# A change to a kernel

A Trainium2 kernel in Tile for eight cores. Each change is traced through the code before it is run; then its result is given, and at the end why.

## The inputs

From the reference program:

~~~python
D_MODEL = 1024
BATCH = 1
SEQ = 1024
DEPTH = 1
CHUNK = 64
N_MIXERS = 3
RMS_EPS = 1e-6
POOL_WINDOWS = (2, 4, 8, 16)
POOL_GROUPS = 4
POOL_GROUP_DIM = D_MODEL // POOL_GROUPS
GDN_HEADS = 8
GDN_HEAD_DIM = D_MODEL // GDN_HEADS
GDN_CONV = 4
FOX_HEADS = 8
FOX_HEAD_DIM = D_MODEL // FOX_HEADS
FOX_BLOCK = 128
MOE_GROUPS = 4
MOE_EXPERTS_PER_GROUP = 4
MOE_EXPERTS = MOE_GROUPS * MOE_EXPERTS_PER_GROUP
MOE_TOP_K = 2
MOE_D_FF = D_MODEL // 2
kernel_name = "hybrid_pool_gdn_fox_hmoe"
~~~

The reference program's inputs, by name, type and shape, before any split over the cores:

~~~text
x: bfloat16 [1, 1024, 1024]
norm_mix_g: bfloat16 [1, 1024]
norm_ffn_g: bfloat16 [1, 1024]
pool_w_in: bfloat16 [1, 1024, 1024]
pool_w_grp: bfloat16 [1, 4, 256, 256]
pool_scale: bfloat16 [1, 1024]
gdn_w_in: bfloat16 [0, 1024, 4112]
gdn_conv_w: bfloat16 [0, 4, 3072]
gdn_a_log: bfloat16 [0, 8]
gdn_dt_bias: bfloat16 [0, 8]
gdn_norm_g: bfloat16 [0, 128]
gdn_w_out: bfloat16 [0, 1024, 1024]
fox_w_in: bfloat16 [0, 1024, 4104]
fox_b_f: bfloat16 [0, 8]
fox_q_norm_g: bfloat16 [0, 128]
fox_k_norm_g: bfloat16 [0, 128]
fox_w_out: bfloat16 [0, 1024, 1024]
moe_w_group: bfloat16 [1, 1024, 4]
moe_b_group: bfloat16 [1, 4]
moe_w_router: bfloat16 [1, 1024, 16]
moe_b_router: bfloat16 [1, 16]
moe_w_gate: bfloat16 [1, 16, 1024, 512]
moe_w_up: bfloat16 [1, 16, 1024, 512]
moe_w_down: bfloat16 [1, 16, 512, 1024]
~~~

## The kernel

This version passes the check below.

~~~python
import ml_dtypes
import numpy as np
from contextlib import ExitStack
import concourse.bass as bass
import concourse.tile as tile
from concourse import mybir
from concourse.masks import make_identity
from concourse.replica_groups import CoreAddress, get_dma_mask_from_physical, logical_to_physical_core_id
F32 = mybir.dt.float32
BF16 = mybir.dt.bfloat16
U32 = mybir.dt.uint32
I32 = mybir.dt.int32
ACT = mybir.ActivationFunctionType
ALU = mybir.AluOpType
AX = mybir.AxisListType
ENG = mybir.EngineType
CAP = 32
QCOL = ((0, 256), (256, 512), (512, 768), (768, 1024))
NQ = len(QCOL)
EPS = 1e-6
WINDOWS = (2, 4, 8, 16)
def input_shard_spec():
    ax = ("core_a", "core_b", "hbm")
    return {
        "moe_w_gate": (None, ax, None, None),
        "moe_w_up": (None, ax, None, None),
        "moe_w_down": (None, ax, None, None),
    }
BW = 128 + 16 + 16
def pool_tables():
    t = np.zeros((2, 128, 4, BW), np.float64)
    for v in range(2):
        for g, w in enumerate(WINDOWS):
            for i in range(128):
                n = min(i + 1, w) if v == 0 else w
                for r in range(max(0, i - w + 1), i + 1):
                    t[v, r, g, i] += 1.0 / n
                t[v, i, g, i] -= 1.0
            if v:
                for row in range(128):
                    for i in range(16):
                        if row % 16 - 16 > i - w:
                            t[v, row, g, 128 + i] = 1.0 / w
    b = t.astype(ml_dtypes.bfloat16)
    b[:, :, :, 144:160] = (t[:, :, :, 0:16] - b[:, :, :, 0:16].astype(np.float64)).astype(ml_dtypes.bfloat16)
    return b.reshape(2, 128, 4 * BW)
def kernel(tc, ins, outs):
    nc = tc.nc
    V, S, G, T, SP = nc.vector, nc.scalar, nc.gpsimd, nc.tensor, nc.sync
    x, out = ins["x"], outs[0]
    out2 = out[0] if len(out.shape) == 3 else out
    with ExitStack() as es:
        cst = es.enter_context(tc.sbuf_pool(name="cst", bufs=1))
        wrk = es.enter_context(tc.sbuf_pool(name="wrk", bufs=2))
        psp = es.enter_context(tc.psum_pool(name="psp", bufs=3))
        psx = es.enter_context(tc.psum_pool(name="psx", bufs=1))
        def sb(shape, dt, name):
            return cst.tile(shape, dt, name=name)
        def ps(shape, dt=F32):
            return psp.tile(shape, dt, name="ps", tag="ps")
        pas = [psx.tile([128, 2, 8, CAP], F32, name=f"pa{i}") for i in range(2)]
        prb = psx.tile([128, 512], F32, name="pr")
        pr, prl = prb[:, 0:20], prb[:, 0:40]
        pcs = [psx.tile([128, 512], F32, name=f"pc{i}") for i in range(2)]
        es.enter_context(tc.manual_schedule())
        xs = sb([128, 1024], BF16, "xs")
        xh = sb([16, 1024], BF16, "xh")
        win = [sb([128, 8, 256], BF16, f"win{g}") for g in range(4)]
        wgrp = sb([128, 4, 2, 256], BF16, "wgrp")
        win_v = ins["pool_w_in"][0].rearrange("(p k) c -> p k c", k=8)
        bt = sb([128, 4, BW], BF16, "bt")
        bt_d = nc.inline_tensor(pool_tables(), name="pool_tab")
        g1u = sb([128, 8], BF16, "g1u")
        scb = sb([128, 1024], BF16, "scb")
        wown = sb([128, 1024], BF16, "wown")
        wq = sb([128, 256], BF16, "wq")
        vec = sb([128, 2, 8], BF16, "vec")
        wra = sb([128, 8, 4], BF16, "wra")
        wrb = sb([128, 8, 16], BF16, "wrb")
        bias = sb([128, 20], BF16, "bias")
        wg = [sb([128, 8, 512], BF16, f"wg{j}") for j in range(2)]
        wu = [sb([128, 8, 512], BF16, f"wu{j}") for j in range(2)]
        wd = [sb([128, 4, 1024], BF16, f"wd{j}") for j in range(2)]
        def load_win(g, k0=0, k1=8, eng=SP):
            return eng.dma_start(out=win[g][:, k0:k1], in_=win_v[:, k0:k1, g * 256:(g + 1) * 256])
        def load_up(t, nm, j, eng, g0=0, g1=4):
            return eng.dma_start(out=t[:].rearrange("p (g e) c -> p g (e c)", g=4)[:, g0:g1],
                                 in_=ins[nm][0, j].rearrange("(g p e) c -> p g (e c)", g=4, p=128)[:, g0:g1])
        def load_dn(j, eng, c0=0, c1=1024):
            return eng.dma_start(out=wd[j][:, :, c0:c1], in_=ins["moe_w_down"][0, j].rearrange("(f p) c -> p f c", p=128)[:, :, c0:c1])
        gpe = "(g p e) -> p g e"
        S.dma_start(out=g1u[:], in_=ins["norm_mix_g"][0].rearrange("(p k) -> p k", k=8))
        S.dma_start(out=vec[:, 0].rearrange("p (g e) -> p g e", g=4), in_=ins["norm_ffn_g"][0].rearrange(gpe, g=4, p=128))
        S.dma_start(out=vec[:, 1].rearrange("p (g e) -> p g e", g=4), in_=ins["pool_scale"][0].rearrange(gpe, g=4, p=128))
        pid = SP.partition_id()
        SP.dma_start(out=xs[:], in_=x[0, bass.ds(pid * 128, 128), :])
        SP.dma_start(out=xh[:], in_=x[0, bass.ds(((pid + 7) % 8) * 128 + 112, 16), :])
        SP.dma_start(out=wq[:], in_=ins["pool_w_grp"][0].rearrange("g (p e) c -> g e p c", e=2)[
            bass.ds(pid // 2, 1), bass.ds(pid % 2, 1)].rearrange("g e p c -> (g e p) c"))
        load_win(3, 0, 4)
        load_win(3, 4, 8)
        load_win(1)
        SP.dma_start(out=wown[:], in_=ins["pool_w_in"][0].rearrange("(p k) c -> k p c", k=8)[bass.ds(pid, 1)].rearrange("k p c -> (k p) c"))
        SP.dma_start(out=bt[:].rearrange("p g c -> p (g c)"), in_=bt_d[bass.ds((pid + 7) // 8, 1)].rearrange("v p c -> (v p) c"))
        load_win(2)
        def hold(dmas, name, reason):
            for d in dmas:
                tc.add_manual_dep(d.ins, name, mybir.DependencyInfo(
                    mybir.DependencyClass.Sync, mybir.DependencyReason.DATA), reason=reason)
        onesb = sb([128, 128], BF16, "onesb")
        V.memset(onesb[:], 1.0)
        wtile = sb([128, 512], BF16, "wtile")
        V.memset(wtile[:], 0.0)
        V.memset(scb[:], 0.0)
        S.dma_start(out=scb[0:128:32], in_=ins["pool_scale"][0:1, :].broadcast_to([4, 1024]))
        epst = sb([128, 1], F32, "epst")
        V.memset(epst[:], EPS)
        onef = sb([16, 128], F32, "onef")
        V.memset(onef[:], 1.0)
        for t in pas:
            V.memset(t[:], 0.0)
        warm = sb([128, 2], F32, "warm")
        S.activation(out=warm[:, 0:1], in_=epst[:], func=ACT.Sqrt)
        def dummy(n, bank=None):
            for _ in range(n):
                pw = ps([128, 512])[:] if bank is None else bank[:].rearrange("p i r c -> p (i r c)")
                T.matmul(pw, lhsT=wtile[:, 0:128], rhs=wtile[:], start=True, stop=True)
        dummy(7)
        idb = sb([128, 128], BF16, "idb")
        G.affine_select(out=idb[:], in_=onesb[:], pattern=[[1, 128]], compare_op=ALU.is_equal,
                        fill=0.0, base=0, channel_multiplier=-1)
        rep = sb([16, 8, 16], F32, "rep")
        G.affine_select(out=rep[:], in_=onef[:].rearrange("p (a b) -> p a b", a=8), pattern=[[0, 8], [1, 16]],
                        compare_op=ALU.is_equal, fill=0.0, base=0, channel_multiplier=-1)
        G.dma_start(out=wrb[:].rearrange("p (g e) c -> p g (e c)", g=4), in_=ins["moe_w_router"][0].rearrange("(g p e) c -> p g (e c)", g=4, p=128))
        G.dma_start(out=wra[:].rearrange("p (g e) c -> p g (e c)", g=4), in_=ins["moe_w_group"][0].rearrange("(g p e) c -> p g (e c)", g=4, p=128))
        gpid = nc.gpsimd.partition_id()
        lg = sb([128, 24], F32, "lg")
        V.memset(lg[:, 0:4], -3.0e38)
        xr = [sb([128, 8, 8, CAP], BF16, f"xr{j}") for j in range(2)]
        yr0 = [sb([128, 2, 512], BF16, f"yr0{b}") for b in range(2)]
        yr1 = [sb([128, 2, c1 - c0], BF16, f"yr1{q}") for q, (c0, c1) in enumerate(QCOL)]
        og = [sb([128, 8, c1 - c0], BF16, f"og{q}") for q, (c0, c1) in enumerate(QCOL)]
        cr = sb([16, 8, 2], F32, "cr")
        vr = sb([128, 8, 80], BF16, "vr")
        qr = sb([128, 4, 2, 2, 20], BF16, "qr")
        ca = sb([16, 8, 16], F32, "ca")
        g1f = sb([128, 8], F32, "g1f")
        V.tensor_copy(g1f[:], g1u[:])
        pm = [ps([128, 4, 128], BF16) for _ in range(2)]
        for k in range(8):
            T.transpose(pm[k // 4][:, k % 4, :], xs[:, k::8], idb[:])
        ph = ps([128, 8, 16], BF16)
        for k in range(8):
            T.transpose(ph[:, k, :], xh[:, k::8], idb[0:16, 0:16])
        wqT = sb([128, 2, 128], BF16, "wqT")
        def q_tr():
            pt = pcs[0][:, 0:128].bitcast(BF16).rearrange("p (e c) -> p e c", e=2)
            for et in range(2):
                T.transpose(pt[:, et], wq[:, et::2], idb[:])
            S.copy(wqT[:], pt)
        ss = sb([128, 2], F32, "ss")
        junk = sb([128, 1024], BF16, "junk")
        S.activation(out=junk[:], in_=xs[:], func=ACT.Square, accum_out=ss[:, 0:1])
        q_tr()
        xhi = [sb([128, 4, 128], BF16, f"xhi{i}") for i in range(2)]
        xlo = [sb([128, 4, 128], BF16, f"xlo{i}") for i in range(2)]
        xgh = sb([128, 8, 16], F32, "xgh")
        xhl = sb([128, 8, 32], BF16, "xhl")
        rs1 = sb([128, 2], F32, "rs1")
        xg = [sb([128, 4, 128], F32, f"xg{i}") for i in range(2)]
        g1b = [g1f[:, 4 * i:4 * i + 4].unsqueeze(2).broadcast_to([128, 4, 128]) for i in range(2)]
        V.tensor_tensor(out=xhi[0][:], in0=pm[0][:], in1=g1b[0], op=ALU.mult)
        V.tensor_tensor(out=xg[1][:], in0=pm[1][:], in1=g1b[1], op=ALU.mult)
        V.tensor_tensor(out=xgh[:], in0=ph[:], in1=g1f[:].unsqueeze(2).broadcast_to([128, 8, 16]), op=ALU.mult)
        V.tensor_tensor(out=xg[0][:], in0=pm[0][:], in1=g1b[0], op=ALU.mult)
        S.copy(xhi[1][:], xg[1][:])
        S.copy(xhl[:, :, 0:16], xgh[:])
        V.tensor_tensor(out=xhl[:, :, 16:32], in0=xgh[:], in1=xhl[:, :, 0:16], op=ALU.subtract)
        S.activation(out=rs1[:, 0:1], in_=ss[:, 0:1], func=ACT.Sqrt, bias=epst[:], scale=1.0 / 1024)
        V.reciprocal(out=rs1[:, 0:1], in_=rs1[:, 0:1])
        S.activation(out=junk[0:16], in_=xh[:], func=ACT.Square, accum_out=ss[0:16, 1:2])
        prs = prb[:, 300:301]
        xT = sb([128, 8, 128], BF16, "xT")
        def rstd_halo():
            T.matmul(prs, lhsT=rep[:].rearrange("p a b -> p (a b)"), rhs=ss[0:16, 1:2], start=True, stop=True)
            S.activation(out=rs1[:, 1:2], in_=prs, func=ACT.Sqrt, bias=epst[:], scale=1.0 / 1024)
            V.reciprocal(out=rs1[:, 1:2], in_=rs1[:, 1:2])
        def all_rows():
            V.stream_shuffle(scb[:].bitcast(F32), scb[:].bitcast(F32), [0] * 32)
        def x_mm(g):
            T.matmul(pcs[g // 2][:, g % 2 * 256:g % 2 * 256 + 256], lhsT=idb[:], rhs=xs[:, g * 256:(g + 1) * 256], start=True, stop=False)
        def x_lo():
            for i in range(2):
                G.tensor_tensor(out=xlo[i][:], in0=xg[i][:], in1=xhi[i][:], op=ALU.subtract)
        uh = sb([128, 4, 256], BF16, "uh")
        ul = sb([128, 4, 256], BF16, "ul")
        hh = sb([128, 4, 256], BF16, "hh")
        hl = sb([128, 4, 256], BF16, "hl")
        zh = sb([128, 4, 2, 128], BF16, "zh")
        zl = sb([128, 4, 2, 128], BF16, "zl")
        ssq = sb([128, 4], F32, "ssq")
        wgs = sb([128, 4, 2, 256], BF16, "wgs")
        def u_mm(g):
            pu = pas[(3, 1, 2, 0).index(g) % 2][:].rearrange("p i r c -> p (i r c)")[:, 0:256]
            pv = ps([128, 256])[:] if g != 1 else prb[:, 0:256]
            def own():
                for k in range(8):
                    T.matmul(pu, lhsT=xhi[k // 4][:, k % 4], rhs=win[g][:, k], start=(k == 0), stop=(k == 7))
                    if g == 3 and k == 3:
                        q_mm()
                        x_tr()
            def halo():
                for s in range(2):
                    for j in range(4):
                        T.matmul(pv[32 * j:32 * j + 32], lhsT=xhl[:, 4 * s + j], rhs=win[g][:, 4 * s + j],
                                 start=(s == 0), stop=(s == 1))
            def ev(i, p, a, b):
                S.activation(out=a[:, g], in_=p, func=ACT.Copy, scale=rs1[:, i:i + 1])
                V.scalar_tensor_tensor(out=b[:, g], in0=p, scalar=rs1[:, i:i + 1], in1=a[:, g],
                                       op0=ALU.mult, op1=ALU.subtract)
            if g % 2:
                own()
                halo()
                ev(0, pu, uh, ul)
                if g == 3:
                    yield
                    rstd_halo()
                ev(1, pv, hh, hl)
            else:
                halo()
                if g == 2:
                    yield
                own()
                ev(1, pv, hh, hl)
                if g == 0:
                    yield
                ev(0, pu, uh, ul)
        def z_mm(g, meanwhile=None):
            pz = ps([128, 2, 128])
            for ct in range(2):
                T.matmul(pz[:, ct], lhsT=uh[:, g, ct::2], rhs=bt[:, g, 0:128], start=(ct == 0), stop=False)
            for ct in range(2):
                T.matmul(pz[:, ct, 0:16], lhsT=hh[:, g, ct::2], rhs=bt[:, g, 128:144], start=False, stop=False)
                T.matmul(pz[:, ct, 0:16], lhsT=hl[:, g, ct::2], rhs=bt[:, g, 128:144], start=False, stop=False)
                if g:
                    T.matmul(pz[:, ct, 0:16], lhsT=uh[:, g, ct::2], rhs=bt[:, g, 144:160], start=False, stop=False)
            for ct in range(2):
                T.matmul(pz[:, ct], lhsT=ul[:, g, ct::2], rhs=bt[:, g, 0:128], start=False, stop=(ct == 1))
            if meanwhile:
                meanwhile()
            S.copy(zh[:, g], pz[:])
            V.tensor_tensor(out=zl[:, g], in0=pz[:], in1=zh[:, g], op=ALU.subtract)
        def y_mm(g):
            c = slice(g * 256, (g + 1) * 256)
            py = pcs[g // 2][:, g % 2 * 256:g % 2 * 256 + 256]
            for ct in range(2):
                T.matmul(py, lhsT=zh[:, g, ct, :], rhs=wgs[:, g, ct, :], start=False, stop=(ct == 1))
            S.activation(out=junk[:, c], in_=py, func=ACT.Square, accum_out=ssq[:, g:g + 1])
        def y_logits(g):
            for ct in range(2):
                T.matmul(prl, lhsT=zh[:, g, ct, :], rhs=qr[:, g, ct].rearrange("p h n -> p (h n)"), start=False, stop=False)
                T.matmul(pr, lhsT=zl[:, g, ct, :], rhs=qh[:, g, ct, :], start=False, stop=(g == 0 and ct == 1))
        vf = sb([128, 2, 8], F32, "vf")
        wf = sb([128, 8, 20], F32, "wf")
        whl = sb([128, 8, 2, 20], BF16, "whl")
        wh, wl = whl[:, :, 0, :], whl[:, :, 1, :]
        qf = sb([128, 2, 20], F32, "qf")
        qhl = sb([128, 2, 2, 20], BF16, "qhl")
        q32 = sb([128, 20], F32, "q32")
        qs = sb([128, 2, 20], BF16, "qs")
        qh, ql = qr[:, :, :, 0, :], qr[:, :, :, 1, :]
        def q_prep():
            k = bass.ds(gpid // 2 * 2, 2)
            G.tensor_copy(vf[:], vec[:])
            G.tensor_tensor(out=vf[:, 1, :], in0=vf[:, 0, :], in1=vf[:, 1, :], op=ALU.mult)
            vb = vf[:, 1, k].unsqueeze(2)
            G.tensor_tensor(out=qf[:, :, 0:4], in0=wra[:, k], in1=vb.broadcast_to([128, 2, 4]), op=ALU.mult)
            G.tensor_tensor(out=qf[:, :, 4:20], in0=wrb[:, k], in1=vb.broadcast_to([128, 2, 16]), op=ALU.mult)
            G.tensor_copy(qhl[:, :, 0], qf[:])
            G.tensor_tensor(out=qhl[:, :, 1], in0=qf[:], in1=qhl[:, :, 0], op=ALU.subtract)
        def q_mm():
            pq = pcs[1][:, 0:40]
            for et in range(2):
                T.matmul(pq, lhsT=wqT[:, et], rhs=qhl[:, et], start=(et == 0), stop=(et == 1))
            V.tensor_reduce(out=q32[:], in_=pq.rearrange("p (h n) -> p n h", h=2), axis=AX.X, op=ALU.add)
            V.tensor_copy(qs[:, 0], q32[:])
            d = V.tensor_tensor(out=qs[:, 1], in0=q32[:], in1=qs[:, 0], op=ALU.subtract)
            hold((load_win(0), SP.dma_start(out=wgrp[:], in_=ins["pool_w_grp"][0].rearrange("g (p e) c -> p g e c", e=2))),
                 d.ins.name, "Q goes first")
        def q_send():
            cc.remote_dma_broadcast_einops(qr[:].rearrange("p g c h n -> p (g c) (h n)"), qs[:].rearrange("p h n -> p (h n)"),
                                           remote_sem=sems[SL + 2], repeat="R p f -> S p R f")
            cc.wait_inc(sems[SL + 2], 16, acquire=[qr[:]])
        def pool_prep():
            vb = vf[:, 0, :].unsqueeze(2)
            G.tensor_tensor(out=wf[:, :, 0:4], in0=wra[:], in1=vb.broadcast_to([128, 8, 4]), op=ALU.mult)
            G.tensor_tensor(out=wf[:, :, 4:20], in0=wrb[:], in1=vb.broadcast_to([128, 8, 16]), op=ALU.mult)
            G.tensor_copy(wh, wf[:])
            G.tensor_tensor(out=wl, in0=wf[:], in1=wh, op=ALU.subtract)
        def scale_w(eng, *gs):
            for g in gs:
                eng.tensor_tensor(out=wgs[:, g], in0=wgrp[:, g],
                                in1=scb[:, g * 256:(g + 1) * 256].unsqueeze(1).broadcast_to([128, 2, 256]), op=ALU.mult)
        woT = sb([128, 4, 2, 128], BF16, "woT")
        vs = sb([128, 80], BF16, "vs")
        sv = sb([128, 4, 20], BF16, "sv")
        def v_tr():
            pt = ps([128, 4, 2, 128], BF16)
            for g in range(4):
                for ct in range(2):
                    T.transpose(pt[:, g, ct, :], wown[:, g * 256 + ct:(g + 1) * 256:2], idb[:])
            S.copy(woT[:], pt[:])
        def v_mm():
            pv = ps([128, 4, 20])
            for g in range(4):
                for ct in range(2):
                    T.matmul(pv[:, g, :], lhsT=woT[:, g, ct, :], rhs=qh[:, g, ct, :], start=(ct == 0), stop=(ct == 1))
            d = V.tensor_copy(vs[:].rearrange("p (g c) -> p g c", g=4), pv[:])
            cc.remote_dma_broadcast_einops(vr[:], vs[:], remote_sem=sems[4], repeat="R p f -> S p R f")
            cc.wait_inc(sems[4], 16, acquire=[vr[:]])
            hold((load_up(wg[0], "moe_w_gate", 0, SP), load_up(wu[0], "moe_w_up", 0, SP), load_up(wg[1], "moe_w_gate", 1, SP, 0, 3)),
                 d.ins.name, "V goes first")
        def x_lo_logits():
            pv = ps([128, 4, 20])
            for k in range(8):
                T.matmul(pv[:], lhsT=xlo[k // 4][:, k % 4], rhs=vr[:, k, :], start=(k == 0), stop=(k == 7))
            V.tensor_scalar(out=sv[:], in0=pv[:], scalar1=rs1[:, 0:1], scalar2=None, op0=ALU.mult)
        def pool_lo():
            for g in range(4):
                T.matmul(pr, lhsT=bt[:, g, 0:128], rhs=sv[:, g, :], start=False, stop=False)
        def x_tr():
            px = ps([128, 8, 128], BF16)
            for k in range(8):
                T.transpose(px[:, k, :], xs[:, k // 2 * 256 + k % 2:k // 2 * 256 + 256:2], idb[:])
            V.tensor_copy(xT[:], px[:])
        def prx():
            for k in range(8):
                T.matmul(prl, lhsT=xT[:, k], rhs=whl[:, k].rearrange("p h n -> p (h n)"), start=(k == 0), stop=False)
        ec = es.enter_context(ExitStack())
        cc = ec.enter_context(tc.collective(
            replica_groups=[list(range(8))],
            shared_outs=[t[:] for t in (*xr, *yr0, *yr1, *og, cr, ca, vr, qr)],
            sems=5 + 2 + NQ + 11 + 3))
        sems = cc.sems
        SB, SY, SG, SL = 5, 7, 7 + NQ, 18 + NQ
        q_prep()
        u3 = u_mm(3)
        next(u3)
        x_mm(3)
        x_mm(1)
        next(u3, None)
        pool_prep()
        G.dma_start(out=bias[:, 0:4], in_=ins["moe_b_group"][0:1, :].broadcast_to([128, 4]))
        G.dma_start(out=bias[:, 4:20], in_=ins["moe_b_router"][0:1, :].broadcast_to([128, 16]))
        q_send()
        upt = sb([128, 128], BF16, "upt")
        G.affine_select(out=upt[:], in_=onesb[:], pattern=[[1, 128]], compare_op=ALU.is_gt,
                        fill=0.0, base=0, channel_multiplier=-1)
        G.affine_select(out=upt[:], in_=upt[:], pattern=[[1, 128]], compare_op=ALU.not_equal,
                        fill=-128.0, base=0, channel_multiplier=-1)
        io16 = sb([128, 16], F32, "io16")
        G.iota(io16[:], pattern=[[1, 16]], base=0, channel_multiplier=0, allow_small_or_imprecise_dtypes=True)
        io2 = sb([128, 2, CAP], BF16, "io2")
        G.iota(io2[:, 0], pattern=[[-1, CAP]], base=CAP - 1 - 128, channel_multiplier=0, allow_small_or_imprecise_dtypes=True)
        G.iota(io2[:, 1], pattern=[[1, CAP]], base=-128, channel_multiplier=0, allow_small_or_imprecise_dtypes=True)
        iosl = sb([128, CAP], BF16, "iosl")
        x_lo()
        list(u_mm(1))
        v_tr()
        all_rows()
        z_mm(3)
        prx()
        u2 = u_mm(2)
        next(u2)
        v_mm()
        next(u2, None)
        z_mm(1)
        G.tensor_copy(iosl[:].unsqueeze(1), io2[:, bass.ds(gpid // 4, 1)])
        scale_w(G, 1)
        u0 = u_mm(0)
        next(u0)
        scale_w(V, 3, 2)
        next(u0, None)
        z_mm(2)
        scale_w(V, 0)
        y_mm(3)
        x_lo_logits()
        y_mm(1)
        z_mm(0)
        x_mm(2)
        y_mm(2)
        x_mm(0)
        y_mm(0)
        for g in (3, 1, 2):
            y_logits(g)
        pool_lo()
        y_logits(0)
        k1 = T.alloc_register("k1")
        T.reg_mov(k1, 1)
        st = sb([128, 16], F32, "st")
        V.reduce_sum(out=st[:, 0:1], in_=ssq[:, 1:4], axis=AX.X)
        V.tensor_scalar(out=st[:, 1:2], in0=st[:, 0:1], scalar1=1.0 / 1024, scalar2=EPS, op0=ALU.mult, op1=ALU.add)
        lsum = sb([128, 20], F32, "lsum")
        V.tensor_reduce(out=lsum[:], in_=prl.rearrange("p (h n) -> p n h", h=2), axis=AX.X, op=ALU.add)
        rms = sb([128, 1], F32, "rms")
        rs2 = sb([128, 1], F32, "rs2")
        S.activation(out=rms[:], in_=ssq[:, 0:1], func=ACT.Sqrt, bias=st[:, 1:2], scale=1.0 / 1024)
        dummy(7)
        V.scalar_tensor_tensor(out=lg[:, 4:24], in0=bias[:], scalar=rms[:], in1=lsum[:], op0=ALU.mult, op1=ALU.add)
        V.reciprocal(out=rs2[:], in_=rms[:])
        hn = sb([128, 1024], BF16, "hn")
        for b in range(2):
            S.activation(out=hn[:, b * 512:(b + 1) * 512], in_=pcs[b][:], func=ACT.Copy, scale=rs2[:])
        gm = sb([128, 8], F32, "gm")
        gi = sb([128, 8], U32, "gi")
        V.max(out=gm[:], in_=lg[:, 0:8])
        V.max_index(out=gi[:], in_max=gm[:], in_values=lg[:, 0:8])
        ne = sb([128, 4], F32, "ne")
        V.tensor_tensor(out=ne[:], in0=gi[:, 0:1].broadcast_to([128, 4]), in1=io16[:, 4:8], op=ALU.not_equal)
        el = sb([128, 16], F32, "el")
        V.scalar_tensor_tensor(out=el[:].rearrange("p (a b) -> p a b", a=4), in0=ne[:].unsqueeze(2).broadcast_to([128, 4, 4]),
                               scalar=-1.0e30, in1=lg[:, 8:24].rearrange("p (a b) -> p a b", a=4), op0=ALU.mult, op1=ALU.add)
        em = sb([128, 8], F32, "em")
        ei = sb([128, 8], U32, "ei")
        V.max(out=em[:], in_=el[:])
        V.max_index(out=ei[:], in_max=em[:], in_values=el[:])
        oh = sb([128, 2, 16], BF16, "oh")
        V.tensor_tensor(out=oh[:], in0=ei[:, 0:2].unsqueeze(2).broadcast_to([128, 2, 16]),
                        in1=io16[:].unsqueeze(1).broadcast_to([128, 2, 16]), op=ALU.is_equal)
        pp = ps([128, 32])
        for o, m in ((0, upt), (16, onesb)):
            for i in range(2):
                T.matmul(pp[:, o:o + 16], lhsT=m[:], rhs=oh[:, i], start=(i == 0), stop=(i == 1))
        S1 = sb([128, 2, 8, CAP], BF16, "S1")
        for j in range(2):
            V.tensor_tensor(out=S1[:, j], in0=pp[:, 0:16].rearrange("p (s j) -> p j s", j=2)[:, j].unsqueeze(2).broadcast_to([128, 8, CAP]),
                            in1=iosl[:].unsqueeze(1).broadcast_to([128, 8, CAP]), op=ALU.is_equal)
        cs = sb([16, 8, 2], F32, "cs")
        V.tensor_scalar(out=cs[:].rearrange("p s j -> p (s j)"), in0=pp[0:16, 16:32], scalar1=float(CAP), scalar2=1.0,
                        op0=ALU.min, op1=ALU.max)
        cc.remote_dma_broadcast_einops(cr[:], cs[:], remote_sem=sems[3], rearrange="R p S f -> S p R f")
        ds_ = [sb([128, 8, 8, CAP], BF16, f"ds{j}") for j in range(2)]
        g2f = vf[:, 0, :]
        ci = sb([1, 2, 8], I32, "ci")
        one8 = sb([1, 8], F32, "one8")
        V.memset(one8[:], 1.0)
        def widths():
            cc.wait_inc(sems[3], 16, acquire=[cr[:]])
            for j in range(2):
                V.tensor_tensor_scan(out=ci[:, j], data0=one8[:], data1=cr[0:1, :, j], initial=0.0, op0=ALU.mult, op1=ALU.add)
        for j in range(2):
            for a in range(4):
                pd = pas[a // 2] if a % 2 else ps([128, 2, 8, CAP])
                k = 2 * a
                for e in range(2):
                    T.matmul(pd[:, e], lhsT=hn[:, a * 256 + e:(a + 1) * 256:2], rhs=S1[:, j], start=True, stop=True)
                ev = S.activation(out=ds_[j][:, :, k, :], in_=pd[:, 0], func=ACT.Copy, scale=g2f[:, k:k + 1])
                V.tensor_scalar(out=ds_[j][:, :, k + 1, :], in0=pd[:, 1], scalar1=g2f[:, k + 1:k + 2], scalar2=None, op0=ALU.mult)
                if j == 1 and a == 0:
                    widths()
                if a % 2 or j == 0:
                    kk = slice(k - 2 * j, k + 2)
                    cc.remote_dma_broadcast_einops(xr[j][:, :, kk, :].rearrange("p r k c -> p r (k c)"),
                                                   ds_[j][:, :, kk, :].rearrange("p s k c -> p s (k c)"),
                                                   remote_sem=sems[2 if j else a // 2], rearrange="R p S f -> S p R f")
            gate_ins = ev
        for a in range(2):
            cc.wait_inc(sems[a], 32, acquire=[xr[0][:, :, 4 * a:4 * a + 4, :]])
        cf = sb([16, 16], F32, "cf")
        V.tensor_copy(cf[:], pp[0:16, 16:32])
        posm = sb([128, 16], BF16, "posm")
        V.tensor_copy(posm[:], pp[:, 0:16])
        pv = posm[:].rearrange("p (s j) -> p j s", j=2)
        cc.remote_dma_broadcast_einops(ca[:], cf[:], remote_sem=sems[2], repeat="R p f -> S p R f")
        cc.wait_inc(sems[2], 48, acquire=[xr[1][:], ca[:]])
        h32 = sb([128, 1024], F32, "h32")
        spk = [T.shape_register(j) for j in range(2)]
        def set_widths():
            _, n = nc.values_load_multi_w_load_instructions(
                ci[:, :, 7], engines=[ENG.PE], min_val=1, max_val=8 * CAP,
                skip_runtime_bounds_check_because="counts clipped to 1..CAP and the sums of 8 of them")
            e = (k1, k1)
            for j in range(2):
                T.move_shape([spk[j]], [[(k1, n[j]), e, e, e]])
        xc = [sb([128, 8, 9 * CAP], BF16, f"xc{j}") for j in range(2)]
        hc = [sb([128, 4, 9 * CAP], BF16, f"hc{j}") for j in range(2)]
        for t in hc:
            G.memset(t[:, :, 0:CAP], 0.0)
        offs = []
        def load_offs(*engs):
            _, o = nc.values_load_multi_w_load_instructions(ci[:, :, 0:7], engines=engs, min_val=0, max_val=7 * CAP,
                skip_runtime_bounds_check_because="sums of at most 7 counts, each clipped to 1..CAP")
            offs[:] = [o[7 * j:7 * j + 7] for j in range(2)]
        def packed(t, j, r):
            up = r // 4
            return t[:, :, up * CAP:(up + 8) * CAP][:, :, bass.ds(offs[j][r - up], CAP)]
        packs = [[[], []] for _ in range(2)]
        def pack(j, *work):
            for r, eng in work:
                c = (eng.copy if eng is S else eng.tensor_copy)(packed(xc[j], j, r), xr[j][:, r]).ins
                for e, b in packs[j][1 - r // 4]:
                    if eng is V or e is not eng:
                        tc.declare_no_dep(c, b, reason="disjoint halves")
                packs[j][r // 4].append((eng, c))
                if eng is V:
                    V.memset(warm[0:1, 0:1], 0.0)
        load_offs(ENG.DVE, ENG.Pool, ENG.Activation)
        pack(0, (4, S), (3, V), (5, S), (2, V), (1, V), (6, V), (0, V), (7, V))
        S.activation(out=warm[:, 1:2], in_=rs2[:], func=ACT.Silu)
        pack(1, *((r, G) for r in (3, 4, 2, 5, 1, 6, 0, 7)))
        hold((load_up(wg[1], "moe_w_gate", 1, SP, 3, 4), load_up(wu[1], "moe_w_up", 1, SP, 0, 2), load_up(wu[1], "moe_w_up", 1, SP, 2, 4),
              load_dn(0, SP), load_dn(1, SP, 0, 512), load_dn(1, SP, 512, 1024)),
             gate_ins.ins.name, "dispatch goes first")
        econ = sb([128, 5], F32, "econ")
        G.memset(econ[:], float(np.e))
        neg1 = sb([128, 1], F32, "neg1")
        G.memset(neg1[:], -1.0)
        gx = sb([128, 5], F32, "gx")
        ge = sb([128, 5], F32, "ge")
        G.tensor_scalar(out=gx[:, 0:4], in0=lg[:, 4:8], scalar1=gm[:, 0:1], scalar2=rs2[:], op0=ALU.subtract, op1=ALU.mult)
        G.tensor_scalar(out=gx[:, 4:5], in0=em[:, 1:2], scalar1=em[:, 0:1], scalar2=rs2[:], op0=ALU.subtract, op1=ALU.mult)
        G.tensor_tensor(out=ge[:], in0=econ[:], in1=gx[:], op=ALU.pow)
        G.tensor_tensor(out=st[:, 4:6], in0=ge[:, 0:2], in1=ge[:, 2:4], op=ALU.add)
        G.tensor_tensor(out=st[:, 6:7], in0=st[:, 4:5], in1=st[:, 5:6], op=ALU.add)
        G.tensor_scalar(out=st[:, 7:8], in0=ge[:, 4:5], scalar1=1.0, scalar2=st[:, 6:7], op0=ALU.add, op1=ALU.mult)
        gt = sb([128, 16], F32, "gt")
        gt2 = sb([128, 16], F32, "gt2")
        G.tensor_scalar(out=gt2[:], in0=oh[:, 1], scalar1=ge[:, 4:5], scalar2=None, op0=ALU.mult)
        G.tensor_tensor(out=gt2[:], in0=gt2[:], in1=oh[:, 0], op=ALU.add)
        Gm = sb([128, 2, 2, 8, 16], BF16, "Gm")
        gtv = gt[:].rearrange("p (s j) -> p j s", j=2)
        def gates():
            G.tensor_tensor(out=st[:, 8:9], in0=st[:, 7:8], in1=neg1[:], op=ALU.pow)
            G.tensor_scalar(out=gt[:], in0=gt2[:], scalar1=st[:, 8:9], scalar2=None, op0=ALU.mult)
        def weigh():
            for j in range(2):
                for h in range(2):
                    G.tensor_tensor(out=Gm[:, j, h], in0=S1[:, j, :, 16 * h:16 * h + 16],
                                    in1=gtv[:, j].unsqueeze(2).broadcast_to([128, 8, 16]), op=ALU.mult)
        GT = sb([128, 4, 128], BF16, "GT")
        hh_ = [sb([128, 4, 2, 8, 16], BF16, f"hx{j}") for j in range(2)]
        def gate_up(j, f, how):
            fc = slice(f * 128, (f + 1) * 128)
            pa = pas[f % 2] if how == "packed" else ps([128, 2, 8, CAP])
            full = how == "full"
            for ks in (range(4), range(4, 8)) if full else (range(8),):
                for i, wt in enumerate((wg[j], wu[j])):
                    for k in ks:
                        po, xi = pa[:, i], xr[j][:, :, k, :]
                        if not full:
                            po = po.rearrange("p r c -> p (r c)").shape_from_register(spk[j])
                            xi = xc[j][:, k, CAP:].shape_from_register(spk[j])
                        T.matmul(po, lhsT=wt[:, k, fc], rhs=xi, start=(k == 0 and (i == 0 or not full)),
                                 stop=(k == 7 and (i == 1 or not full)))
            sl = wrk.tile([128, 8, CAP], F32, name="sl")
            S.activation(out=sl[:], in_=pa[:, 0], func=ACT.Silu)
            if how == "packed":
                V.tensor_tensor(out=hc[j][:, f, CAP:], in0=sl[:].rearrange("p r c -> p (r c)"),
                                in1=pa[:, 1].rearrange("p r c -> p (r c)"), op=ALU.mult)
            else:
                V.tensor_tensor(out=hh_[j][:, f].rearrange("p h r c -> p r h c"),
                                in0=sl[:].rearrange("p r (h c) -> p r h c", h=2),
                                in1=pa[:, 1].rearrange("p r (h c) -> p r h c", h=2), op=ALU.mult)
        def unpack(j, f0, f1, aside=0):
            for r in range(8):
                (G if r >= 8 - aside else V).tensor_copy(hh_[j][:, f0:f1, :, r, :],
                              packed(hc[j], j, r)[:, f0:f1].rearrange("p f (h c) -> p f h c", h=2))
        ys0 = [sb([128, 2, 512], BF16, f"ys0{b}") for b in range(2)]
        ys1 = [sb([128, 2, c1 - c0], BF16, f"ys1{q}") for q, (c0, c1) in enumerate(QCOL)]
        out_v = out2.rearrange("(r p) c -> p r c", p=128)
        def arms(engines):
            for arm in tc.SwitchCoreId(engines, n=128):
                me = arm.logical % 8
                phys = [logical_to_physical_core_id(arm.logical - me + r, 0) for r in range(8)]
                yield me, [CoreAddress.from_physical(p) for p in phys], [get_dma_mask_from_physical(p, phys[0]) for p in phys]
        def give_back(cc, src, dst, sem, done=None):
            cc.remote_dma_broadcast_einops(dst[:].rearrange("p a c -> p (a c)"), src[:].rearrange("p a c -> p (a c)"),
                                           remote_sem=sem, rearrange="R (S a) f -> S (R a) f", local_sem=done)
            cc.wait_inc(sem, 16, acquire=[dst[:]])
        def down0(b, hs=(0, 1)):
            for h in hs:
                py = ps([128, 512])
                for f in range(4):
                    T.matmul(py[:], lhsT=hh_[0][:, f, h].rearrange("p r c -> p (r c)"), rhs=wd[0][:, f, b * 512:(b + 1) * 512],
                             start=(f == 0), stop=(f == 3))
                if h == b:
                    V.tensor_copy(ys0[b][:, h, :], py[:])
                else:
                    S.copy(ys0[b][:, h, :], py[:])
        def down1(q):
            c0, c1 = QCOL[q]
            for h in range(2):
                py = ps([128, c1 - c0])
                for f in range(4):
                    T.matmul(py[:], lhsT=hh_[1][:, f, h].rearrange("p r c -> p (r c)"), rhs=wd[1][:, f, c0:c1],
                             start=(f == 0), stop=(f == 3))
                if h == 0:
                    ev = V.tensor_copy(ys1[q][:, h, :], py[:])
                else:
                    S.copy(ys1[q][:, h, :], py[:])
            return ev
        def combine_first(q):
            c0, c1 = QCOL[q]
            pf = pas[q][:].rearrange("p i r c -> p (i r c)") if q < 2 else pcs[q - 2][:]
            pf = pf[:, 0:c1 - c0]
            b, d = c0 // 512, c0 % 512
            for h in range(2):
                T.matmul(pf, lhsT=GT[:, h, :], rhs=yr0[b][:, h, d:d + c1 - c0], start=(h == 0), stop=False)
            return pf
        def combine_second(q, pf, dst, base):
            for h in range(2):
                T.matmul(pf, lhsT=GT[:, 2 + h, :], rhs=yr1[q][:, h, :], start=False, stop=(h == 1))
            V.tensor_tensor(out=dst, in0=pf, in1=base, op=ALU.add)
        done_inc = (2 + NQ) * nc.gpsimd.remote_dma_broadcast_local_sem_inc
        PAIRWISE = (2, 3)
        def parts(q, masks):
            if q in PAIRWISE:
                at = range(SG + 3 + 4 * PAIRWISE.index(q), SG + 7 + 4 * PAIRWISE.index(q))
                return [(at[k], [2 * k, 2 * k + 1]) for k in range(4)]
            if q == 0:
                return [(SG, list(range(8)))]
            return [(SG + 2 * q - 1 + i, [r for r in range(8) if (masks[r] != 0xffff) == i]) for i in range(2)]
        def gather(q):
            for me, at, masks in arms([ENG.Pool]):
                if me:
                    sem = next(sem for sem, cores in parts(q, masks) if me in cores)
                    for p0, p1 in ((0, 64), (64, 128)) if masks[me] != 0xffff else ((0, 128),):
                        cc.remote_dma(og[q][p0:p1, me, :], og[q][p0:p1, 0, :], remote_sem=sems[sem], pid=at[0].pnc,
                                      routing_id=at[0].rid, dma_engine_mask=masks[me], local_sem=sems[SL + 1])
                    cc.wait_inc(sems[SL + 1], 16, acquire_for_writing=[og[q][:, 0, :]], block_collective=q == NQ - 1)
                else:
                    for sem, cores in parts(q, masks):
                        there = [r for r in cores if r]
                        cc.wait_inc(sems[sem], 16 * len(there), acquire=[og[q][:, r:r + 1] for r in there])
        def store(*what, behind=None):
            for me, at, masks in arms([ENG.SP]):
                for q, i, n0, n1 in what if me == 0 else ():
                    c0, c1 = QCOL[q]
                    there = parts(q, masks)[i][1][n0:n1]
                    runs = [r for r in there if r - 1 not in there]
                    ds = [SP.dma_start(out=out_v[:, r:r + n, c0:c1], in_=og[q][:, r:r + n, :]) for r in runs
                          for n in [next(n for n in range(1, 9) if r + n not in there)]]
                    if behind is not None:
                        hold(ds, behind.ins.name, "the return goes first")
        gate_up(0, 0, "full")
        set_widths()
        cm = sb([1, 1], I32, "cm")
        V.tensor_reduce(out=cm[:], in_=ca[0:1].rearrange("p r e -> p (r e)"), axis=AX.X, op=ALU.max)
        gate_up(0, 1, "packed")
        for b in range(2):
            S.copy(h32[:, b * 512:(b + 1) * 512], pcs[b][:])
        for f in range(2, 4):
            gate_up(0, f, "packed")
        gate_up(1, 0, "packed")
        unpack(0, 1, 4, 4)
        gates()
        gate_up(1, 1, "packed")
        unpack(1, 0, 2)
        gate_up(1, 2, "packed")
        gate_up(1, 3, "packed")
        unpack(1, 2, 4, 4)
        weigh()
        down0(0)
        give_back(cc, ys0[0], yr0[0], sems[SB], sems[SL])
        def second(q):
            ev = down1(q)
            give_back(cc, ys1[q], yr1[q], sems[SY + q], sems[SL])
            return ev
        def finish(q):
            combine_second(q, combine_first(q), og[q][:, 0, :], h32[:, QCOL[q][0]:QCOL[q][1]])
            gather(q)
        second(0)
        second(1)
        pg = ps([128, 4, 128], BF16)
        for j in range(2):
            for h in range(2):
                T.transpose(pg[:, 2 * j + h, :], Gm[:, j, h].rearrange("p s c -> p (s c)"), idb[:])
        V.tensor_copy(GT[:], pg[:])
        down0(1, (0,))
        finish(0)
        down0(1, (1,))
        give_back(cc, ys0[1], yr0[1], sems[SB + 1], sems[SL])
        ev = second(2)
        store((0, 0, 0, 6), behind=ev)
        finish(1)
        last = second(3)
        store((0, 0, 6, 8), (1, 0, 0, 8), (1, 1, 0, 8), behind=last)
        finish(2)
        finish(3)
        store(*((q, i, 0, 2) for q in PAIRWISE for i in range(4)))
        cc.wait_inc(sems[SL], done_inc, acquire_for_writing=[t[:] for t in (*ys0, *ys1)], block_collective=True)
        most = nc.values_load(cm[:], min_val=0, max_val=128)
        ec.close()
        groups = [list(range(8))]
        def slots(r):
            for j in range(2):
                V.scalar_tensor_tensor(out=S1[:, j], in0=pv[:, j].unsqueeze(2).broadcast_to([128, 8, CAP]), scalar=float(-CAP * r),
                                       in1=iosl[:].unsqueeze(1).broadcast_to([128, 8, CAP]), op0=ALU.add, op1=ALU.is_equal)
                for h in range(2):
                    V.tensor_tensor(out=Gm[:, j, h], in0=S1[:, j, :, 16 * h:16 * h + 16],
                                    in1=gtv[:, j].unsqueeze(2).broadcast_to([128, 8, 16]), op=ALU.mult)
            pg = ps([128, 4, 128], BF16)
            for j in range(2):
                for h in range(2):
                    T.transpose(pg[:, 2 * j + h, :], Gm[:, j, h].rearrange("p s c -> p (s c)"), idb[:])
            V.tensor_copy(GT[:], pg[:])
        def add_up():
            for q, (c0, c1) in enumerate(QCOL):
                combine_second(q, combine_first(q), h32[:, c0:c1], h32[:, c0:c1])
        def more(r):
            slots(r)
            for j in range(2):
                for k in range(8):
                    pd = ps([128, 8, CAP])
                    T.matmul(pd[:], lhsT=hn[:, k // 2 * 256 + k % 2:k // 2 * 256 + 256:2], rhs=S1[:, j], start=True, stop=True)
                    V.tensor_scalar(out=ds_[j][:, :, k, :], in0=pd[:], scalar1=g2f[:, k:k + 1], scalar2=None, op0=ALU.mult)
            with tc.collective(replica_groups=groups, shared_outs=[t[:] for t in (*xr, *yr0, *yr1)], sems=3 + NQ) as c2:
                for j in range(2):
                    c2.remote_dma_broadcast_einops(xr[j][:].rearrange("p r k c -> p r (k c)"),
                                                   ds_[j][:].rearrange("p s k c -> p s (k c)"),
                                                   remote_sem=c2.sems[0], rearrange="R p S f -> S p R f")
                c2.wait_inc(c2.sems[0], 32, acquire=[t[:] for t in xr])
                for j in range(2):
                    for f in range(4):
                        gate_up(j, f, "full")
                for b in range(2):
                    down0(b)
                    give_back(c2, ys0[b], yr0[b], c2.sems[1 + b])
                for q in range(NQ):
                    down1(q)
                    give_back(c2, ys1[q], yr1[q], c2.sems[3 + q])
                add_up()
        with tc.If(most > CAP):
            add_up()
            for r in range(1, 128 // CAP):
                more(r)
            for q, (c0, c1) in enumerate(QCOL):
                V.tensor_copy(hn[:, c0:c1], h32[:, c0:c1])
            with tc.collective(replica_groups=groups, shared_outs=[t[:] for t in og], sems=NQ) as c3:
                for q, (c0, c1) in enumerate(QCOL):
                    c3.remote_dma_broadcast_einops(og[q][:], hn[:, c0:c1], remote_sem=c3.sems[q], repeat="R p f -> S p R f")
                for q, (c0, c1) in enumerate(QCOL):
                    c3.wait_inc(c3.sems[q], 16, acquire=[og[q][:]])
                    SP.dma_start(out=out_v[:, :, c0:c1], in_=og[q][:])
~~~

## The check

Each version is built for the chip and then run in the instruction-level simulator with its race detector on. The run must end, and the outputs must be finite and agree with the reference within bounds. A version can fail by a data race, a semaphore race, a deadlock, NaN or inf, wrong values, a read of memory that it has not written, or a refusal by the build. The simulator fills memory that was never written with NaN and refuses most reads of bytes that still belong to an earlier tile. Tile gives a tile its slot at its first write; tiles of one tag take their slots in the order in which the code first writes them, while other ready work may be reordered; a deadlock over slots is found when the kernel is built.

## Change 1, to the kernel above

~~~diff
--- before.py
+++ after.py
@@ -456,7 +456,9 @@
                 for e in range(2):
                     T.matmul(pd[:, e], lhsT=hn[:, a * 256 + e:(a + 1) * 256:2], rhs=S1[:, j], start=True, stop=True)
                 ev = S.activation(out=ds_[j][:, :, k, :], in_=pd[:, 0], func=ACT.Copy, scale=g2f[:, k:k + 1])
-                V.tensor_scalar(out=ds_[j][:, :, k + 1, :], in0=pd[:, 1], scalar1=g2f[:, k + 1:k + 2], scalar2=None, op0=ALU.mult)
+                gate_ins = V.tensor_tensor(out=ds_[j][:, :, k + 1, :], in0=pd[:, 1],
+                                           in1=g2f[:, k + 1:k + 2].unsqueeze(2).broadcast_to([128, 8, CAP]), op=ALU.mult)
+                tc.declare_no_dep(gate_ins.ins, ev.ins, reason="other rows")
                 if j == 1 and a == 0:
                     widths()
                 if a % 2 or j == 0:
@@ -464,7 +466,6 @@
                     cc.remote_dma_broadcast_einops(xr[j][:, :, kk, :].rearrange("p r k c -> p r (k c)"),
                                                    ds_[j][:, :, kk, :].rearrange("p s k c -> p s (k c)"),
                                                    remote_sem=sems[2 if j else a // 2], rearrange="R p S f -> S p R f")
-            gate_ins = ev
         for a in range(2):
             cc.wait_inc(sems[a], 32, acquire=[xr[0][:, :, 4 * a:4 * a + 4, :]])
         cf = sb([16, 16], F32, "cf")
~~~

### Trace

1. Hunk by hunk.
 - Hunk 1 replaces `V.tensor_scalar(... scalar1=g2f[:, k + 1:k + 2] ...)` with `V.tensor_tensor` on a broadcast of the same column. It reads `pd[:, 1]` (PSUM, tag `ps`, or `pas[0]`/`pas[1]`) and writes `ds_[j][:, :, k + 1, :]`.
 - The same hunk adds `tc.declare_no_dep(gate_ins.ins, ev.ins, reason="other rows")` between this Vector instruction and the Scalar one before it.
 - Hunk 2 drops `gate_ins = ev`. The later `hold(..., gate_ins.ins.name, "dispatch goes first")` now names the Vector instruction.
 - No semaphore, tag or tile size changes.

2. Operand shapes of the new instruction. `g2f = vf[:, 0, :]` is F32 [128, 8]. The slice is [128, 1], `unsqueeze(2)` gives [128, 1, 1], and `broadcast_to([128, 8, CAP])` gives [128, 8, 32]. `pd[:, 1]` is [128, 8, 32], and so is the output, in BF16. One tensor input is in PSUM and one in SBUF, within the limit of one PSUM tensor input. Output element (p, s, c) is pd * g2f[p, k+1], the value computed before. `vf` was written in `q_prep` by GpSimd long before. The operands are legal and the values equal.

3. Is `gate_ins` bound wherever `hold` uses it? Its last binding is at j=1, a=3, k=6: the Vector write of row 7. `hold` takes `.ins.name`, which this result has, as `ev.ins` does. The weight loads behind it are delayed by a Vector end instead of a Scalar end. Their destinations (`wg[1]`, `wu[1]`, `wd`) do not depend on which of the two ends later. That change affects timing only.

4. What does the declaration exempt? In `pack`, `tc.declare_no_dep(c, b, ...)` has the later instruction first and the earlier second; the new line has the same order. It removes the edge from `ev` (Scalar) to the Vector instruction. "Other rows" concerns `ds_`: for j=0, a=0, Scalar writes row k=0 and Vector row 1; for a=2, rows 4 and 5; for j=1, a=3, rows 6 and 7. In `ds_` the two writes touch disjoint bytes, so the stated reason holds there.

5. Is the same true of the source? `pd = pas[a // 2] if a % 2 else ps([128, 2, 8, CAP])`. Per partition it holds 2 × 8 × 32 × 4 = 2048 bytes, exactly one bank. `pd[:, 0]` is bytes 0–1023 and `pd[:, 1]` is bytes 1024–2047 of that same bank, over all 128 partitions. The two instructions therefore read one bank in every quadrant. The Trainium skill (PSUM — Partial Sum Buffer) states that Scalar and Vector on one bank × quadrant at once raise `PSUM_COLLISION`, reads against reads and disjoint columns included, and that colliding reads mostly return wrong data.

6. Does another path order the pair? First trip, j=0, a=0:
 - the two matmuls, e=0 and e=1, fill the bank;
 - `ev` needs `pd[:, 0]`, and as the bank is shared it follows both matmuls;
 - the Vector read needs the e=1 matmul, then only its own queue and `g2f`.
 
 Its inputs do not include anything `ev` writes. Contrast `gate_up`, where the Vector multiply reads `sl`, written by the Scalar Silu, and `z_mm`, where the subtract reads `zh`, written by `S.copy`. Here no such operand exists.

7. Could queue history order them? Middle trip, j=0, a=2: Scalar's previous work is row 2 from a=1, and Vector's is row 3. Both are released by the same matmuls of a=2. Separate engines have separate streams, and the send that follows waits for both only afterwards. At j=1, a=0, `widths()` comes after the pair, so it delays Vector only from a=1 on. Last trip, a=3 on `pas[1]`, has the same form. No wait remains between the two reads on any of the eight trips.

8. Would they really overlap? Each streams 256 elements per partition, a few hundred nanoseconds, starting from the same matmul completion. Overlap is the ordinary case, and even without it nothing orders the pair.

9. Remaining places. The broadcast to `xr` reads both rows of `ds_`, so it depends on both writers; the edge between those writers is not needed for that. Semaphore counts 32 and 48 are untouched. How the declaration is applied inside the builder is not printed; its name and its use in `pack` give removal of the edge.

10. Weighing: shapes, values and the moved `gate_ins` close. The declaration, justified for `ds_`, also frees the two reads of one PSUM bank, from the first trip onward. The forecast is a bank conflict between Scalar and Vector, reported as a data race.

Verdict before the run: it fails with a data race (chance of passing: 9 in 100).

### Result

The version failed with a data race.

~~~text
concourse.bass_interp.WorkerRaceCondition: Worker process crashed during simulation: 1 (exit code 1), 2 (exit code 1), 4 (exit code 1), 5 (exit code 1), 6 (exit code 1), 7 (exit code 1), 8 (exit code 1)
Worker 1 raised bass_rust.PsumBankConflict: PSUM bank conflict (core 0): DVE READ(ps_595) and the earlier Activation READ(ps_595) both use PSUM bank 2, partitions 0-31, and nothing orders them: the earlier instruction is Activation instruction #33 and engine DVE is only synchronized with Activation instructions through #31. Two engines may not access one 2048-byte PSUM bank within the same 32-partition quadrant at the same time, reads included and whether or not their bytes overlap (here partitions 0-127 on Activation and 0-127 on DVE): the bank is one single-ported RAM per partition and the h [cut]
Prior Instruction I-598 : ACT Activation wait:S[PE_88]>=215 out=[dt.bfloat16@ds0_590_set:[[2048, 128], [256, 8], [1, 32]]] in=[dt.float32@ps_595_set:[[512, 128], [1, 256]], 0, dt.float32@vf_259_set:[[16, 128], [1, 1]], 0] func=ActivationFunctionType.Copy  update:S[Activation_88]++1 layer=timed_kernel
Current Instruction I-599 : DVE TensorTensor wait:S[PE_88]>=215 out=[dt.bfloat16@ds0_590_set+32:[[2048, 128], [256, 8], [1, 32]]] in=[dt.float32@ps_595_set+256:[[512, 128], [1, 256]], dt.float32@vf_259_set+1:[[16, 128], [0, 8], [0, 32]]] op=AluOpType.mult  update:S[DVE_88]++1 layer=timed_kernel
Prior Instruction Traceback:
File "kernel.py", line 458, in kernel
ev = S.activation(out=ds_[j][:, :, k, :], in_=pd[:, 0], func=ACT.Copy, scale=g2f[:, k:k + 1])
~~~

## Trying a fix

Steps 5 to 8 already found this fault. Prior instruction I-598, the Activation read of `ps_595` from offset 0, and current I-599, the DVE read from offset 256, both wait only for PE_88 >= 215 and share PSUM bank 2; the declared exemption removed their edge, so that line alone must go.

~~~diff
--- before.py
+++ after.py
@@ -459,5 +459,4 @@
                 gate_ins = V.tensor_tensor(out=ds_[j][:, :, k + 1, :], in0=pd[:, 1],
                                            in1=g2f[:, k + 1:k + 2].unsqueeze(2).broadcast_to([128, 8, CAP]), op=ALU.mult)
-                tc.declare_no_dep(gate_ins.ins, ev.ins, reason="other rows")
                 if j == 1 and a == 0:
                     widths()
~~~

Without the declaration, Tile again orders the Vector read of `pd[:, 1]` after the Scalar read of `pd[:, 0]` in the same bank, on all eight trips. The tensor_tensor form and the Vector `gate_ins` stay. Shapes, values, tags and semaphore counts match the passing kernel. The remaining risk is the broadcast of `g2f` or the moved hold behind the Vector instruction, neither of which adds a cycle of waits. Chance of passing: 93 in 100.

The patched version passed the check.

The pass confirms that dropping the declaration suffices in the simulator; the patched version was not run on a chip. The patch cures the fault and keeps `V.tensor_tensor` and the Vector `gate_ins`. It gives up the declared freedom of each pair. With each half of `pd` in a bank of its own, the declaration would be harmless, since the `ds_` rows are disjoint.

## Why change 1 failed

The deciding rule is on the Trainium skill's PSUM page: two engines need an order between them wherever they touch one bank in one quadrant, reads and disjoint columns included. In the passing kernel the same two reads stood on the same bank without the declaration, so the ordering that Tile puts on two engines in one bank protected them.

A chip could be harmed: by the same page, such reads at the same time raise `PSUM_COLLISION` and mostly return wrong data.

The trace in hindsight. Steps 5 and 6 decided it, and both hold: one bank by byte count, then no operand that orders Vector behind `ev`. The pair that the message reports is the one of the first trip, j=0, a=0.

Step 9 left open how the builder applies the declaration; the message settles that, since no wait between the two reads remains, and the patched version passes once that line is gone. Step 8's overlap was an estimate: the two identical PE waits show a common release, but the checker reports missing order, and a collision in time was not run. The trace named no second fault, and the run of the patched version showed none.

To carry over. When a no-dependency declaration between Scalar and Vector instructions is justified by disjoint outputs, check their PSUM inputs too: two accesses to one 2048-byte bank in the same 32-partition quadrant, reads of disjoint halves included, still need an order, from that edge or from another wait.
